# A change to a kernel

A Trainium2 kernel in raw Bass. Each change is traced through the code before it is run; then its result is given, and at the end why.

## The inputs

From the reference program:

~~~python
D_MODEL = 1024
BATCH = 1
SEQ = 512
DEPTH = 2
GRID_W = 64
CTX_LEN = 256
NORM_EPS = 1e-6
HEAD_DIM = D_MODEL // 16
GLA_HEADS = 4
GLA_DV = HEAD_DIM
GLA_DK = HEAD_DIM // 2
GLA_GATE_RANK = 16
GLA_TAU = 16.0
GLA_CHUNK = 64
NAT_HEADS = 4
NAT_DH = HEAD_DIM
NAT_WIN_R = 8
NAT_WIN_C = 16
DIFF_HEADS = 4
DIFF_DH = HEAD_DIM
Q_BLOCK = 128
ROPE_BASE = 10000.0
PEER_HEADS = 8
PEER_NKEYS = 128
PEER_EXPERTS = PEER_NKEYS * PEER_NKEYS
PEER_QDIM = 128
PEER_HALF = PEER_QDIM // 2
PEER_TOPK = 16
PEER_TOKEN_BLOCK = 128
GLA_WIDTH = GLA_HEADS * GLA_DV
NAT_WIDTH = NAT_HEADS * NAT_DH
DIFF_WIDTH = DIFF_HEADS * 2 * DIFF_DH
MIX_WIDTH = GLA_WIDTH + NAT_WIDTH + DIFF_WIDTH
PROJ_SIZES = (GLA_HEADS * GLA_DK, GLA_HEADS * GLA_DK, GLA_WIDTH, GLA_WIDTH, GLA_GATE_RANK, GLA_GATE_RANK,
              NAT_WIDTH, NAT_WIDTH, NAT_WIDTH, DIFF_WIDTH, DIFF_WIDTH, DIFF_WIDTH)
PROJ_WIDTH = sum(PROJ_SIZES)
kernel_name = "hybrid_gla_natten_diffattn_peer_dit"
def setup_inputs(seed: int = 0) -> dict:
    key = jax.random.key(seed)
    ks = jax.random.split(key, 21)
    D = D_MODEL
    def nrm(k, shape, s):
        return jax.random.normal(k, shape, jnp.float32) * s
    return {
        "x": nrm(ks[0], (BATCH, SEQ, D), 1.0),
        "c": nrm(ks[1], (BATCH, D), 1.0),
        "ctx": nrm(ks[2], (BATCH, CTX_LEN, D), 1.0),
        "c_ctx": nrm(ks[3], (D,), 1.0),
        "ada_w": nrm(ks[4], (DEPTH, D, 6 * D), 0.5 * D ** -0.5),
        "ada_b": nrm(ks[5], (DEPTH, 6 * D), 0.01),
        "norm1_g": 1.0 + nrm(ks[6], (DEPTH, D), 0.02),
        "norm2_g": 1.0 + nrm(ks[7], (DEPTH, D), 0.02),
        "w_in": nrm(ks[8], (DEPTH, D, PROJ_WIDTH), D ** -0.5),
        "gla_gate_up": nrm(ks[9], (DEPTH, 2, GLA_GATE_RANK, GLA_HEADS * GLA_DK), GLA_GATE_RANK ** -0.5),
        "gla_gate_b": 1.0 + nrm(ks[10], (DEPTH, 2, GLA_HEADS * GLA_DK), 0.1),
        "gla_norm_g": 1.0 + nrm(ks[11], (DEPTH, GLA_WIDTH), 0.02),
        "nat_rpb": nrm(ks[12], (DEPTH, NAT_HEADS, 2 * NAT_WIN_R - 1, 2 * NAT_WIN_C - 1), 0.1),
        "diff_lambda": nrm(ks[13], (DEPTH, 4, DIFF_DH), 0.1),
        "diff_norm_g": 1.0 + nrm(ks[14], (DEPTH, DIFF_WIDTH), 0.02),
        "w_out": nrm(ks[15], (DEPTH, MIX_WIDTH, D), MIX_WIDTH ** -0.5),
        "peer_wq": nrm(ks[16], (DEPTH, D, PEER_HEADS * PEER_QDIM), D ** -0.5),
        "peer_subkeys": nrm(ks[17], (DEPTH, 2, PEER_NKEYS, PEER_HALF), PEER_HALF ** -0.5),
        "peer_u": nrm(ks[18], (DEPTH, PEER_EXPERTS, D), D ** -0.5),
        "peer_v": nrm(ks[19], (DEPTH, PEER_EXPERTS, D), PEER_HEADS ** -0.5),
        "final_g": 1.0 + nrm(ks[20], (D,), 0.02),
    }
def setup_inputs(seed=0):
    import zlib
    import numpy as np
    out = dict(_drawn_inputs(seed))
    spreads = {}
    factors = {'ada_b': 3.184,
     'norm1_g': 5.821,
     'norm2_g': 15.387,
     'gla_gate_b': 5.074,
     'gla_norm_g': 8.0,
     'nat_rpb': 8.0,
     'diff_lambda': 5.866,
     'diff_norm_g': 37.867,
     'final_g': 8.747}
    for name, (base, spread) in spreads.items():
        noise = np.random.default_rng([zlib.crc32(name.encode()), seed]).standard_normal(out[name].shape)
        drawn = base * np.exp(spread * noise) if base else spread * noise
        out[name] = jnp.asarray(drawn.astype(out[name].dtype))
    for name, factor in factors.items():
        out[name] = (out[name] * factor).astype(out[name].dtype)
    return out
~~~

## The kernel

This version passes the check below. Parts that the changes do not touch are left out, as marked.

~~~python
from contextlib import ExitStack
from math import exp as _exp
import numpy as np
import concourse.bass as bass
from concourse import mybir
ALU = mybir.AluOpType
ACT = mybir.ActivationFunctionType
F32 = mybir.dt.float32
U8 = mybir.dt.uint8
U32 = mybir.dt.uint32
AX_X = mybir.AxisListType.X
P = 128
# ... lines 13 to 21 left out
GQ, GK, GV, GR, GG = 0, 128, 256, 512, 768
# ... lines 23 to 31 left out
PH, TOPK, NKEYS = 8, 16, 128
SLOTS = PH * TOPK
EXPERTS = NKEYS * NKEYS
RING = 8
# ... lines 36 to 63 left out
class Stage:
    def __init__(self, nc, name):
        self.nc, self.name, self.sems, self.gathers, self.stack = nc, name, [], [], ExitStack()
    def sem(self, name):
        s = self.stack.enter_context(self.nc.semaphore(f"{self.name}_{name}"))
        self.sems.append(s)
        return s
    def sb(self, name, shape, dt=F32):
        return self.stack.enter_context(self.nc.sbuf_tensor(f"{self.name}_{name}", shape, dt))
    def ps(self, name, shape):
        return self.stack.enter_context(self.nc.psum_tensor(f"{self.name}_{name}", shape, F32))
# ... lines 75 to 92 left out
    def link(ins):
        count[0] += 1
        ins.then_inc(sem, 1)
        eng.wait_ge(sem, count[0])
# ... lines 97 to 103 left out
def setup(nc, m):
    NC, RINGW = 12, 4
    with Stage(nc, "setup") as st:
# ... lines 107 to 111 left out
        acc = st.ps("acc", [P, 4, 512])
# ... lines 113 to 117 left out
        with nc.Block() as block:
# ... lines 119 to 148 left out
            def _(pe):
# ... lines 150 to 153 left out
                for c in range(NC):
# ... lines 155 to 157 left out
                    for k in range(KD):
                        mm = nc.tensor.matmul(acc[0:2, c % 4], m.silu[:, :, k], w[:, c % RINGW, k],
# ... lines 160 to 173 left out
def norm_modulate(nc, m, l, gain, which, t0, HT, st, block, ht, rows_of, H=None, after=None, squares=True):
# ... lines 175 to 242 left out
    def _(pe):
        for i, t in enumerate(tiles):
# ... lines 245 to 248 left out
            for k in range(KD):
                mm = nc.tensor.transpose(tr[:, i % 2, k // 4, (k % 4) * P:(k % 4 + 1) * P],
# ... lines 251 to 254 left out
def project(nc, m, l, HT, PR, scratch):
    last = l == DEPTH - 1
    WR, BANKS = 2, 4
    with Stage(nc, f"proj{l}") as st:
        w = st.sb("w", [P, WR, KD, 512])
        acc = st.ps("acc", [P, BANKS, 512])
# ... lines 261 to 264 left out
        with nc.Block() as block:
            def product(pe, i):
# ... lines 267 to 275 left out
                for k in range(KD):
                    mm = nc.tensor.matmul(acc[:, i % BANKS, 0:wd], HT[:, k, t * P:(t + 1) * P], w[:, c % WR, k, 0:wd],
# ... lines 278 to 304 left out
def build(nc, a, out, stop=None, keep=None):
# ... lines 306 to 313 left out
    with ExitStack() as ctx:
        def sb(name, shape, dt=F32):
            return ctx.enter_context(nc.sbuf_tensor(name, shape, dt))
# ... lines 317 to 321 left out
        m.ident = m.small[:, 0:P]
# ... lines 323 to 325 left out
        m.ug = [ctx.enter_context(nc.semaphore(f"u_rows{i}")) for i in range(RING)]
        m.vg = [ctx.enter_context(nc.semaphore(f"v_rows{i}")) for i in range(RING)]
# ... lines 328 to 333 left out
def layer(nc, m, l, stop):
    t0 = CT if l == DEPTH - 1 else 0
    with nc.sbuf_tensor(f"Y{l}", [P, NT, D], F32) as Y:
        with nc.sbuf_tensor(f"PR{l}", [P, NT, PROJ], F32) as PR:
            with nc.sbuf_tensor(f"HT{l}", [P, KD, TOK], F32) as HT:
# ... lines 339 to 361 left out
def gla(nc, m, l, PR, Y):
# ... lines 363 to 365 left out
    with ExitStack() as ctx:
        def sb(name, shape):
            return ctx.enter_context(nc.sbuf_tensor(f"gla{l}_{name}", shape, F32))
        QT, KT = sb("QT", [P, TOK]), sb("KT", [P, TOK])
        B = sb("B", [P, 2, NT, P + 1])
        QW = sb("QW", [P, 2, TOK])
        S = sb("S", [P, 2, NT, 256])
        gla_gates(nc, m, l, PR, QT, KT, B, QW, S, orders)
        gla_scores(nc, m, l, t0, PR, Y, QT, KT, B, QW, S, orders)
def gla_gates(nc, m, l, PR, QT, KT, B, QW, S, orders):
    with Stage(nc, f"gates{l}") as st:
# ... lines 377 to 381 left out
        U = st.sb("U", [P, 2, 256])
        tr = st.ps("tr", [P, 2, 512])
        Z = st.ps("Z", [P, 2, 1024])
        acc = st.ps("acc", [P, 2, 512])
# ... lines 386 to 391 left out
        with nc.Block() as block:
# ... lines 393 to 397 left out
            def _(pe):
                pe.wait_ge(small, 32)
                nc.tensor.transpose(acc[:, 0, 0:2], brow[:], m.small[0:2, 0:2]).then_inc(btr, 1)
                for t in range(NT):
# ... lines 402 to 407 left out
                    for d in range(2):
                        mm = nc.tensor.transpose(tr[0:16, t % 2, (2 + d) * P:(3 + d) * P],
# ... lines 410 to 500 left out
def gla_scores(nc, m, l, t0, PR, Y, QT, KT, B, QW, S, orders):
    tiles = [(d, t) for d in range(2) for t in range(t0, NT)]
    n_dir = NT - t0
    BANKS = 6
    POOL_HEADS = 2
    with Stage(nc, f"glascore{l}") as st:
# ... lines 507 to 510 left out
        A = st.sb("A", [P, 2, HEADS, P])
        sc = st.ps("sc", [P, BANKS, 512])
        O = st.ps("O", [P, 2, 512])
# ... lines 514 to 517 left out
        with nc.Block() as block:
# ... lines 519 to 525 left out
            def _(act):
                def decay(n):
# ... lines 528 to 531 left out
                    nc.scalar.activation(F, F, ACT.Exp, scale=-1.0 / TAU).then_inc(decays, 1)
# ... lines 533 to 543 left out
                for d in range(2):
                    act.wait_ge(loaded, 16 * (d + 1))
                    nc.scalar.activation(masks[:, d], levels[:], ACT.Copy).then_inc(masked, 1)
                    if d == 0:
                        diagonal(0)
                for n, (d, t) in enumerate(tiles):
# ... lines 550 to 553 left out
                    if d == 0:
                        act.wait_ge(outs, n + 1)
                        nc.scalar.activation(Y[:, t, 0:256], O[:, n % 2, 0:256], ACT.Copy).then_inc(ev0, 1)
            @block.gpsimd
            def _(pool):
                nc.gpsimd.memset(Q[:], 0.0).then_inc(zeroed, 1)
                pool.wait_ge(zeroed, 1)
                for n, (d, t) in enumerate(tiles):
# ... lines 562 to 564 left out
                    for h, rows in enumerate(head_rows[:POOL_HEADS]):
                        if n or h:
                            pool.wait_ge(qhat, POOL_HEADS * n + h)
                        nc.gpsimd.tensor_tensor(Q[rows, n % 2, 0:NLEV - 1, h], K[rows, n % 3],
                                                bcast(QT[rows, t * P:(t + 1) * P], 1, NLEV - 1), ALU.mult).then_inc(qhat, 1)
                    pool.wait_ge(qown, n + 1)
                    pool.wait_ge(qhat, POOL_HEADS * (n + 1))
                    nc.gpsimd.tensor_tensor(K[:, n % 3], K[:, n % 3], bcast(KT[:, t * P:(t + 1) * P], 1, NLEV - 1),
                                            ALU.mult).then_inc(khat, 1)
            @block.tensor
            def _(pe):
                def output(n):
# ... lines 577 to 582 left out
                    for h in range(HEADS):
                        mm = nc.tensor.matmul(O[:, n % 2, 64 * h:64 * h + 64], A[:, n % 2, h], PR[:, t, GV + 64 * h:GV + 64 * h + 64],
                                              start=False, stop=h == HEADS - 1, skip_group_check=True)
                    mm.then_inc(outs, 1)
# ... lines 587 to 600 left out
            def _(dve):
# ... lines 602 to 620 left out
                def evacuate(n):
                    d, t = tiles[n]
                    if d == 1:
# ... lines 624 to 626 left out
                        nc.vector.tensor_tensor(Y[:, t, 0:256], Y[:, t, 0:256], O[:, n % 2, 0:256], ALU.add).then_inc(ev1, 1)
# ... lines 628 to 632 left out
                for n, (d, t) in enumerate(tiles):
                    if n >= 2:
                        dve.wait_ge(outs, n - 1)
                    for lv in range(NLEV):
# ... lines 637 to 640 left out
                        if lv == 0:
                            nc.vector.tensor_tensor(A[:, n % 2], src, mask, ALU.mult).then_inc(cps, 1)
# ... lines 643 to 656 left out
def attention(nc, m, l, PR, Y, kind):
# ... lines 658 to 670 left out
    with Stage(nc, f"{kind}{l}") as st:
        QT, KT = st.sb("QT", [P, CQ, 2, TOK]), st.sb("KT", [P, CQ, TOK])
        E = st.sb("E", [P, 2, maps, TOK])
        AT = st.sb("AT", [P, 2, TOK])
        stat = st.sb("stat", [P, 3, 16])
        S = st.ps("S", [P, 2, 1024])
        tr = st.ps("tr", [P, 2, 512])
        O = st.ps("O", [P, 2, 512])
        names = ("prep", "evq", "evk", "scores", "negs", "exps", "sums", "chain", "probs", "trs", "eva", "evb", "outs",
                 "oev")
        prep, evq, evk, scores, negs, exps, sums, chain, probs, trs, eva, evb, outs, oev = (st.sem(x) for x in names)
        loads, zeroed = st.sem("loads"), st.sem("zeroed")
        if diff:
# ... lines 684 to 687 left out
            lams, lexp = st.sem("lams"), st.sem("lexp")
        else:
# ... lines 690 to 697 left out
            g_gains, g_silus, g_chain, g_mean, g_root = (st.sem(x) for x in ("ggains", "gsilus", "gchain", "gmean", "groot"))
            rotary, biases, biased, pchain = st.sem("rotary"), st.sem("biases"), st.sem("biased"), st.sem("pchain")
        with nc.Block() as block:
            @block.sync
            def _(sp):
# ... lines 703 to 709 left out
                for half in range(2):
                    for h in range(HEADS):
                        src = bass.AP(row.tensor, (l * HEADS + h) * 15 * GRID_W * P + GRID_W - 1, [[P - 1, GRID_W], [GRID_W * P, 15], [1, GRID_W]])
                        sp.dma_start(bias[GRID_W * half:GRID_W * half + GRID_W, h, half:half + 15], src).then_inc(biases, 16)
            @block.gpsimd
            def _(pool):
# ... lines 716 to 720 left out
                for h in range(HEADS):
                    nc.gpsimd.tensor_tensor(b[:, h], b[:, h], bcast(m.window, 1, 14), ALU.add).then_inc(biased, 1)
# ... lines 723 to 737 left out
            def _(pe):
                for t in range(NT):
# ... lines 740 to 742 left out
                    for c in range(CQ):
                        mm = nc.tensor.transpose(S[:, t % 2, 512 + c * P:512 + (c + 1) * P], PR[:, t, k0 + c * P:k0 + (c + 1) * P], m.ident)
                    for c in range(CQ if t >= tq else 0):
                        mm = nc.tensor.transpose(S[:, t % 2, c * P:(c + 1) * P], PR[:, t, q0 + c * P:q0 + (c + 1) * P], m.ident)
                    mm.then_inc(prep, 1)
# ... lines 748 to 750 left out
                def score(u):
                    t, h = units[u]
                    for j in range(maps):
# ... lines 754 to 756 left out
                        c, half = (h, j) if diff else (h // 2, h % 2)
                        q = QT[:, c, half, t * P:(t + 1) * P]
                        for a, b in ((0, 512), (512, TOK)) if wide[u] else ((0, CTX),):
                            mm = nc.tensor.matmul(S[:, g % 2, a:b], q, KT[:, c, a:b], start=True, stop=True)
                        mm.then_inc(scores, 1)
                def output(u):
# ... lines 763 to 769 left out
                    for c in range(nk):
                        mm = nc.tensor.matmul(O[:, u % 2, 0:dv], AT[:, u % 2, c * P:(c + 1) * P],
                                              PR[:, c, v0 + h * dv:v0 + (h + 1) * dv], start=c == 0, stop=c == nk - 1)
                    mm.then_inc(outs, 1)
                score(0)
                for u, (t, h) in enumerate(units):
# ... lines 776 to 782 left out
                    for c in range(keys[u] // P):
                        mm = nc.tensor.transpose(tr[:, c // 4, (c % 4) * P:(c % 4 + 1) * P], E[:, u % 2, 0, c * P:(c + 1) * P], m.ident)
                    mm.then_inc(trs, 1)
# ... lines 786 to 789 left out
            def _(act):
# ... lines 791 to 804 left out
                def exponentials(u):
# ... lines 806 to 809 left out
                    for j in range(maps):
# ... lines 811 to 813 left out
                        if diff or not wide[u]:
                            nc.scalar.activation(E[:, s, j, 0:nk], S[:, g % 2, 0:nk], ACT.Exp, bias=neg,
                                                 accum_out=stat[:, r, 4 + j:5 + j]).then_inc(exps, 1)
                        else:
                            nc.scalar.activation(E[:, s, 0, 0:CTX], S[:, g % 2, 0:CTX], ACT.Exp, bias=neg,
                                                 accum_out=stat[:, r, 4:5])
                            nc.scalar.activation(E[:, s, 0, CTX:TOK], SB[:, s], ACT.Exp, bias=neg,
                                                 accum_out=stat[:, r, 5:6]).then_inc(exps, 1)
                def final(u):
# ... lines 823 to 828 left out
                    nc.scalar.activation(sq[:, 0:dv], O[:, u % 2, 0:dv], ACT.Square, scale=factor,
                                         accum_out=rstat[:, 0, u:u + 1]).then_inc(oev, 1)
                exponentials(0)
                for u in range(N):
# ... lines 833 to 838 left out
                    nc.scalar.activation(AT[:, u % 2, 0:n], tr[:, 0, 0:n], ACT.Copy).then_inc(eva, 1)
# ... lines 840 to 850 left out
            def _(dve):
# ... lines 852 to 858 left out
                if diff:
# ... lines 860 to 862 left out
                    nc.vector.tensor_tensor_reduce(out=sq[:, 64:128], in0=lam[:, 2], in1=lam[:, 3], scale=1.0, scalar=0.0,
                                                   op0=ALU.mult, op1=ALU.add, accum_out=lamv[:, 1:2]).then_inc(lams, 1)
# ... lines 865 to 867 left out
                def maxima(u):
                    t, h = units[u]
                    s, r, nk = u % 2, u % 3, keys[u]
                    for j in range(maps):
# ... lines 872 to 880 left out
                        link(nc.vector.tensor_tensor_reduce(
                            out=SB[:, s], in0=S[:, g % 2, CTX:TOK], in1=bias[:, h, first:first + 8].rearrange("p r c -> p (r c)"),
                            scale=1.0, scalar=stat[:, r, 2:3], op0=ALU.add, op1=ALU.max, accum_out=stat[:, r, 3:4]))
                        nc.vector.tensor_scalar(stat[:, r, 0:1], stat[:, r, 3:4], -1.0, None, ALU.mult).then_inc(negs, 1)
                def combine(u):
# ... lines 886 to 889 left out
                    if diff:
# ... lines 891 to 893 left out
                        nc.vector.scalar_tensor_tensor(out=E[:, s, 0, 0:nk], in0=E[:, s, 1, 0:nk], scalar=stat[:, r, 10:11],
                                                       in1=E[:, s, 0, 0:nk], op0=ALU.mult, op1=ALU.add).then_inc(probs, 1)
# ... lines 896 to 900 left out
                def final(u):
                    t, h = units[u]
                    dve.wait_ge(outs, u + 1)
                    nc.vector.tensor_scalar(Y[:, t, y0 + h * dv:y0 + (h + 1) * dv], O[:, u % 2, 0:dv], stat[:, u % 3, 8:9],
                                            None, ALU.mult).then_inc(oev, 1)
                done = None if diff else linker(dve, g_chain)
                def gla_output(step):
# ... lines 908 to 910 left out
                    elif step == 1:
                        done(nc.vector.tensor_reduce(g_stat[:, 0, 0:n], g_sq[:, tq:NT].rearrange("p t (h v) -> p (t h) v", v=64),
                                                     AX_X, ALU.add))
                    elif step == 2:
                        nc.vector.tensor_scalar(g_stat[:, 1, 0:n], g_stat[:, 0, 0:n], 1.0 / 64, EPS, ALU.mult, ALU.add).then_inc(g_mean, 1)
                    elif step == 3:
                        dve.wait_ge(g_gains, 16)
                        done(nc.vector.tensor_tensor(o, o, bcast(g_gain[:], 1, n_out), ALU.mult))
                    elif step == 4:
                        dve.wait_ge(g_silus, 1)
                        done(nc.vector.tensor_tensor(o, o, g_silu[:, tq:NT], ALU.mult))
# ... lines 922 to 924 left out
                    else:
                        for i in range(n_out):
                            oh = Y[:, tq + i, 0:256].rearrange("p (h v) -> p h v", v=64)
                            nc.vector.tensor_tensor(oh, oh, stretch(g_stat[:, 3, i * HEADS:(i + 1) * HEADS].rearrange(
                                "p (h o) -> p h o", o=1), 64), ALU.mult)
# ... lines 930 to 949 left out
def out_project(nc, m, l, t0, Y):
# ... lines 951 to 953 left out
    with Stage(nc, f"out{l}") as st:
        w = st.sb("w", [P, KD, D])
        gate = st.sb("gate", [P, 2, D])
        YT = st.sb("YT", [P, KD, TOK])
        part = st.sb("part", [P, 2, 512])
        tr = st.ps("tr", [P, 2, 2, 512])
        acc = st.ps("acc", [P, 4, 512])
        gain, junk = st.sb("gain", [P, 512]), st.sb("junk", [P, D])
        squared = st.sem("squared")
        gains, means, roots, chain, normed = (st.sem(x) for x in ("gains", "means", "roots", "chain", "normed"))
        ws, gates, trs, ev0, ev1, prods, scaled, added = (st.sem(x) for x in (
            "w", "gates", "trs", "ev0", "ev1", "prods", "scaled", "added"))
        with nc.Block() as block:
# ... lines 967 to 973 left out
            def _(pe):
                for i, t in enumerate(tiles):
# ... lines 976 to 978 left out
                    for k in range(KD):
                        if k == KD // 2:
                            pe.wait_ge(normed, i + 1)
                        mm = nc.tensor.transpose(tr[:, i % 2, k // 4, (k % 4) * P:(k % 4 + 1) * P],
                                                 Y[:, t, k * P:(k + 1) * P], m.ident)
                    mm.then_inc(trs, 1)
                pe.wait_ge(ws, 16)
                for i, t in enumerate(tiles):
                    pe.wait_ge(ev0, i + 1)
                    pe.wait_ge(ev1, i + 1)
                    for half in range(2):
                        j = 2 * i + half
                        if j >= 4:
                            pe.wait_ge(scaled, j - 3)
                        for k in range(KD):
                            mm = nc.tensor.matmul(acc[:, j % 4], YT[:, k, t * P:(t + 1) * P], w[:, k, half * 512:(half + 1) * 512],
                                                  start=k == 0, stop=k == KD - 1)
                        mm.then_inc(prods, 1)
            @block.scalar
            def _(act):
                act.wait_ge(means, 1)
                nc.scalar.activation(rstat[:, 2, 0:n], rstat[:, 1, 0:n], ACT.Sqrt).then_inc(roots, 1)
                for i, t in enumerate(tiles):
                    act.wait_ge(trs, i + 1)
                    nc.scalar.activation(YT[:, 0:4, t * P:(t + 1) * P], tr[:, i % 2, 0].rearrange("p (k n) -> p k n", n=P),
                                         ACT.Copy).then_inc(ev0, 1)
                for i, t in enumerate(tiles):
# ... lines 1006 to 1008 left out
                    nc.scalar.activation(junk[:], m.X[:, t], ACT.Square, accum_out=m.ssq[:, t:t + 1]).then_inc(squared, 1)
            @block.vector
            def _(dve):
                link = linker(dve, chain)
                nc.vector.tensor_scalar(rstat[:, 1, 0:n], rstat[:, 0, 0:n], 1.0 / 128, EPS, ALU.mult, ALU.add).then_inc(means, 1)
                dve.wait_ge(gains, 16)
                link(nc.vector.tensor_scalar(gain[:], gain[:], 1.0 - lam_init(l), None, ALU.mult))
# ... lines 1016 to 1022 left out
                for i, t in enumerate(tiles):
                    for h in range(HEADS):
                        o = Y[:, t, 512 + h * 128:640 + h * 128]
                        ins = nc.vector.scalar_tensor_tensor(out=o, in0=o, scalar=rstat[:, 3, i * HEADS + h:i * HEADS + h + 1],
                                                             in1=gain[:, h * 128:(h + 1) * 128], op0=ALU.mult, op1=ALU.mult)
# ... lines 1028 to 1032 left out
                for i, t in enumerate(tiles):
                    for half in range(2):
                        j = 2 * i + half
# ... lines 1036 to 1038 left out
                        nc.vector.tensor_tensor(part[:, j % 2], acc[:, j % 4], gate[:, 0 if t < CT else 1, half * 512:(half + 1) * 512],
                                                ALU.mult).then_inc(scaled, 1)
            @block.gpsimd
            def _(pool):
                for i, t in enumerate(tiles):
                    for half in range(2):
                        j = 2 * i + half
                        x = m.X[:, t, half * 512:(half + 1) * 512]
                        pool.wait_ge(scaled, j + 1)
                        nc.gpsimd.tensor_tensor(x, x, part[:, j % 2], ALU.add).then_inc(added, 1)
def finish(nc, m, out):
    with Stage(nc, "finish") as st:
        g, junk, stat, y = st.sb("g", [P, D]), st.sb("junk", [P, D]), st.sb("stat", [P, 4, LT]), st.sb("y", [P, LT, D])
        rows, ssq, mean, root, inv, ys, stored = (st.sem(x) for x in ("rows", "ssq", "mean", "root", "inv", "y", "stored"))
        with nc.Block() as block:
# ... lines 1054 to 1061 left out
            def _(act):
                for t in range(LT):
                    if t:
                        act.wait_ge(ssq, t)
                    nc.scalar.activation(junk[:], m.X[:, CT + t], ACT.Square, accum_out=stat[:, 0, t:t + 1]).then_inc(ssq, 1)
# ... lines 1067 to 1069 left out
            def _(dve):
                dve.wait_ge(ssq, LT)
                nc.vector.tensor_scalar(stat[:, 1], stat[:, 0], 1.0 / D, EPS, ALU.mult, ALU.add).then_inc(mean, 1)
# ... lines 1073 to 1076 left out
                for t in range(LT):
                    nc.vector.scalar_tensor_tensor(out=y[:, t], in0=m.X[:, CT + t], scalar=stat[:, 3, t:t + 1], in1=g[:],
                                                   op0=ALU.mult, op1=ALU.mult).then_inc(ys, 1)
def peer(nc, m, l, t0):
    with ExitStack() as ctx:
        def sb(name, shape, dt=F32):
            return ctx.enter_context(nc.sbuf_tensor(f"peer{l}_{name}", shape, dt))
        H = sb("H", [P, NT, D])
        QT = sb("QT", [P, PH, (NT + 1) * P])
        sub = sb("sub", [P, NKEYS])
        s = Model()
        s.QT, s.sub, s.H = QT, sub, H
        s.val, s.idx = sb("val", [P, 2, PH, TOPK]), sb("idx", [P, 2, PH, TOPK], U32)
        s.top, s.pos = sb("top", [P, PH, TOPK]), sb("pos", [P, PH, TOPK], U32)
        s.rest, s.cand = sb("rest", [P, 2, NKEYS]), sb("cand", [P, 256])
        s.idxf, s.part, s.partf = sb("idxf", [P, 2, PH, TOPK]), sb("part", [P, 2, SLOTS], U32), sb("partf", [P, 2, SLOTS])
        s.hot, s.sel = sb("hot", [P, SLOTS, TOPK]), sb("sel", [P, 3, SLOTS])
        s.soft, s.sums = sb("soft", [P, SLOTS]), sb("sums", [P, 2, PH])
        s.expert, s.gate = sb("expert", [P, 2, SLOTS], U32), sb("gate", [P, 2, SLOTS])
        s.iota = m.iota
        with nc.sbuf_tensor(f"H2T{l}", [P, KD, TOK], F32) as HT:
            peer_queries(nc, m, l, t0, HT, s)
# ... lines 1099 to 1105 stand in the diff
        if t0 < CT:
            peer_tiles(nc, m, l, 0, CT, 1, s)
        peer_tiles(nc, m, l, CT, NT, 0, s)
def peer_queries(nc, m, l, t0, HT, s):
    spans = [(t0 * P, t0 * P + 256), (t0 * P + 256, TOK)]
    work = [(h, a, b) for a, b in spans for h in range(PH)]
    SEARCH_AT = [3, 7, 10, 12] if t0 == 0 else [3, 7, 11, 15]
    SOFT_AFTER = 13 if t0 == 0 else 15
    with Stage(nc, f"query{l}") as st:
        w = st.sb("w", [P, KD, D])
        rows = st.sb("rows", [NKEYS, 2, 64])
        scratch = st.sb("scratch", [P, 6, D])
        acc = st.ps("acc", [P, 2, 512])
        ps = st.ps("keys", [P, 2, 512])
        sems = search_sems(st)
        ws = [st.sem("w0"), st.sem("w1")]
        ht = st.sem("ht0"), st.sem("ht1")
        keys, trs, turned, prods = (st.sem(x) for x in ("keys", "trs", "turned", "prods"))
        with nc.Block() as block:
# ... lines 1125 to 1132 left out
            def _(pe):
                pe.wait_ge(keys, 16)
                nc.tensor.transpose(ps[:, 0, 0:NKEYS], rows[:].rearrange("n s d -> n (s d)"), m.ident).then_inc(trs, 1)
                for i, (h, a, b) in enumerate(work):
                    if i in SEARCH_AT:
                        step = SEARCH_AT.index(i)
                        pe.wait_ge(turned, 1)
                        key_scores(nc, pe, s, sems, ps, step, s.QT[:, :, t0 * P:(t0 + 1) * P], 2 * step + 2)
# ... lines 1141 to 1146 left out
                    for k in range(KD):
                        mm = nc.tensor.matmul(acc[:, i % 2, 0:b - a], w[:, k, h * P:(h + 1) * P], HT[:, k, a:b],
                                              start=k == 0, stop=k == KD - 1)
                    mm.then_inc(prods, 1)
            @block.scalar
            def _(act):
                for i, (h, a, b) in enumerate(work):
                    act.wait_ge(prods, i + 1)
                    nc.scalar.activation(s.QT[:, h, a:b], acc[:, i % 2, 0:b - a], ACT.Copy).then_inc(sems.queries, 1)
# ... lines 1156 to 1158 left out
            def _(dve):
# ... lines 1160 to 1162 left out
                nc.vector.tensor_copy(s.sub[:], ps[:, 0, 0:NKEYS]).then_inc(turned, 1)
                for h in range(PH):
                    search(nc, dve, link, s, sems, ps, h)
                select(nc, dve, link, s, sems, l, 0, 0)
def key_scores(nc, pe, s, sems, ps, step, queries, ready):
# ... lines 1168 to 1170 left out
    for n in range(2 * step, 2 * step + 2):
        j, h = divmod(n, PH)
        for half in range(2):
            rows = slice(64 * half, 64 * half + 64)
            mm = nc.tensor.matmul(ps[:, half, n % 2 * NKEYS:(n % 2 + 1) * NKEYS], queries[rows, h, j * P:(j + 1) * P],
                                  s.sub[rows], start=True, stop=True)
    mm.then_inc(sems.keyed, 1)
def search(nc, dve, link, s, sems, ps, n):
    h = n % PH
# ... lines 1180 to 1182 left out
    for half in range(2):
        ins = nc.vector.max(val[:, half, 0:8], ps[:, half, cols])
    link(ins)
    for half in range(2):
        nc.vector.max_index(idx[:, half, 0:8], val[:, half, 0:8], ps[:, half, cols])
        ins = nc.vector.match_replace(s.rest[:, half], val[:, half, 0:8], ps[:, half, cols], NEG)
    ins.then_inc(sems.searched, 1)
    dve.wait_ge(sems.searched, n + 1)
    for half in range(2):
        ins = nc.vector.max(val[:, half, 8:16], s.rest[:, half])
    link(ins)
    for half in range(2):
        nc.vector.max_index(idx[:, half, 8:16], val[:, half, 8:16], s.rest[:, half])
    cand = s.cand[:].rearrange("p (i j) -> p i j", j=TOPK)
    link(nc.vector.tensor_tensor(cand, stretch(val[:, 0].rearrange("p (i o) -> p i o", o=1), TOPK), bcast(val[:, 1], 1, TOPK), ALU.add))
# ... lines 1198 to 1203 left out
def select(nc, dve, link, s, sems, l, j, place):
    largest = s.top[:, :, 0:1]
    nc.vector.tensor_tensor(s.soft[:].rearrange("p (h k) -> p h k", k=TOPK), s.top[:], stretch(largest, TOPK),
# ... lines 1207 to 1212 left out
    for half in range(2):
        link(nc.vector.tensor_tensor(s.hot[:], stretch(s.partf[:, half].rearrange("p (n o) -> p n o", o=1), TOPK),
                                     bcast(s.iota, 1, SLOTS), ALU.is_equal))
        hot = s.hot[:].rearrange("p (h k) j -> p h k j", h=PH)
        link(nc.vector.tensor_tensor(hot, hot, bcast(s.idxf[:, half], 2, TOPK), ALU.mult))
        link(nc.vector.tensor_reduce(s.sel[:, half], s.hot[:], AX_X, ALU.add))
    link(nc.vector.scalar_tensor_tensor(out=s.sel[:, 2], in0=s.sel[:, 0], scalar=float(NKEYS), in1=s.sel[:, 1],
                                        op0=ALU.mult, op1=ALU.add))
    dve.wait_ge(sems.soft, j + 1)
    soft = s.soft[:].rearrange("p (h k) -> p h k", k=TOPK)
    link(nc.vector.tensor_reduce(s.sums[:, 0], soft, AX_X, ALU.add))
    link(nc.vector.reciprocal(s.sums[:, 1], s.sums[:, 0]))
    link(nc.vector.tensor_tensor(s.gate[:, place].rearrange("p (h k) -> p h k", k=TOPK), soft,
                                 stretch(s.sums[:, 1].rearrange("p (h o) -> p h o", o=1), TOPK), ALU.mult))
    nc.vector.tensor_scalar(s.expert[:, place], s.sel[:, 2], float(l * EXPERTS), None, ALU.add).then_inc(sems.chosen, 1)
# ... lines 1228 to 1231 left out
def search_sems(st):
    sems = Model()
    sems.queries, sems.keyed, sems.searched, sems.shifted, sems.soft, sems.chosen, sems.chain = (
        st.sem(x) for x in ("queries", "keyed", "searched", "shifted", "soft", "chosen", "chain"))
    return sems
def peer_tiles(nc, m, l, first, end, stream, s):
    with Stage(nc, f"gate{l}_{stream}") as st:
        gates = st.sem("gates")
        with nc.Block() as block:
            @block.sync
            def _(sp):
                sp.dma_start(s.G[:], row_bcast(mod_row(m, l, stream, 5))).then_inc(gates, 16)
                sp.wait_ge(gates, 16)
    u_rows, v_rows = (m.a[n].rearrange("l e d -> (l e) d") for n in ("peer_u", "peer_v"))
    more = l + 1 < DEPTH
    CHUNKS, CW = 8, 256
    MOD_AT, MOD_ADD = [2, 3, 4, 5, 9, 10, 11, 12], [6, 13]
# ... lines 1249 to 1262 stand in the diff
            with nc.Block() as block:
                @block.gpsimd
                def _(pool):
                    for h in range(NH + 1):
                        if h == PH:
                            pool.wait_ge(sems.chosen, 1)
                        for k in range(TOPK):
                            if h < NH:
                                n = h * TOPK + k
                                if n >= RING:
                                    pool.wait_ge(dots, n - RING + 1)
                                pool.indirect_dma_start(s.U[:, n % RING], None, u_rows, bass.IndirectOffsetOnAxis(
                                    ap=s.expert[:, n // SLOTS, n % SLOTS:n % SLOTS + 1], axis=0)).then_inc(ug[n % RING], 16)
                            if h:
                                n = (h - 1) * TOPK + k
                                if n >= RING:
                                    pool.wait_ge(sums, n - RING + 1)
                                pool.indirect_dma_start(s.V[:, n % RING], None, v_rows, bass.IndirectOffsetOnAxis(
                                    ap=s.expert[:, n // SLOTS, n % SLOTS:n % SLOTS + 1], axis=0)).then_inc(vg[n % RING], 16)
                    for done in ug + vg:
                        pool.wait_ge(done, 16 * (2 * SLOTS // RING))
# ... lines 1284 to 1289 left out
                                sp.wait_ge(modded, i)
                            sp.dma_start(s.ada[:], w[:, :, bass.ds(t * (CHUNKS * CW // 2) + i * CW, CW)]).then_inc(adas, 16)
                            if i % 4 == 0:
                                if i:
                                    sp.wait_ge(stored, 16 * (i // 4))
                                for row in range(2):
                                    sp.dma_start(s.rows[row:row + 1], b[:, bass.ds(t * (CHUNKS * CW // 2) + i * CW, 4 * CW)]).then_inc(rows_in, 16)
                            if i % 4 == 3:
                                sp.wait_ge(added, i // 4 + 1)
                                sp.dma_start(m.mods[l + 1][:, bass.ds(t * (CHUNKS * CW // 2) + (i - 3) * CW, 4 * CW)],
                                             s.rows[:]).then_inc(stored, 16)
                        sp.wait_ge(stored, 16 * (CHUNKS // 4))
                @block.scalar
                def _(act):
                    nc.scalar.activation(s.h[:], s.H[:, bass.ds(t, 2), :], ACT.Copy).then_inc(h_now, 1)
                    nc.scalar.activation(s.q[:], s.QT[:, :, bass.ds((t + 1) * P, 2 * P)], ACT.Copy).then_inc(sems.queries, 1)
# ... lines 1306 to 1317 stand in the diff
                                                 ACT.Gelu_apprx_tanh).then_inc(gelus, 1)
                @block.tensor
                def _(pe):
                    for h in range(NH + 1):
                        if h in STEPS:
                            key_scores(nc, pe, s, sems, ps, STEPS[h], s.q, 1)
                        if more and h in MOD_AT:
                            i = MOD_AT.index(h)
                            pe.wait_ge(adas, 16 * (i + 1))
                            if i >= 4 and i % 2 == 0:
                                pe.wait_ge(added, 1)
                            for k in range(KD):
# ... lines 1330 to 1360 stand in the diff
                        gate = s.gate[:, h // PH, (h % PH) * TOPK:(h % PH + 1) * TOPK]
                        dve.wait_ge(gelus, h + 1)
                        nc.vector.tensor_tensor(s.w[:, cols], gate, s.gelu[:, cols], ALU.mult).then_inc(weights, 1)
                        if h in STEPS:
# ... lines 1365 to 1371 stand in the diff
                            dve.wait_ge(modded, 4 * (i + 1))
                            dve.wait_ge(rows_in, 32 * (i + 1))
                            nc.vector.tensor_tensor(s.rows[:], s.rows[:], mod[0:2].rearrange("p a b -> p (a b)"), ALU.add).then_inc(added, 1)
                    add_out(1)
def kernel(**inputs):
    import numpy as _np
    import concourse.bacc as _bacc
    from concourse import mybir as _mybir
    from concourse.bass_utils import run_bass_kernel_spmd as _run
    nc = _bacc.Bacc("TRN2", target_bir_lowering=False, num_devices=1)
    arrays, args = {}, {}
    for name, a in list(inputs.items()) + list(shape_constants().items()):
        a = _np.ascontiguousarray(a)
        arrays[f"in_{name}_dram"] = a
        args[name] = nc.dram_tensor(f"in_{name}_dram", a.shape, _mybir.dt.from_np(a.dtype), kind="ExternalInput").ap()
# ... lines 1387 to 1390 left out
~~~

## The check

Each version is built for the chip and then run in the instruction-level simulator with its race detector on. The run must end, and the outputs must be finite and agree with the reference within bounds. A version can fail by a data race, a semaphore race, a deadlock, NaN or inf, wrong values, a read of memory that it has not written, or a refusal by the build. The simulator fills memory that was never written with NaN and refuses most reads of bytes that still belong to an earlier tile. The race detector takes semaphore waits and drains, with what follows from them, as order. Queue order serves between TensorE's matmuls and transposes, except in the row-tile case below; on another engine it does not order a compute instruction's write after an earlier compute instruction's read, whatever the distance. It also counts as data races, when nothing orders them, two engines on one PSUM bank and 32-partition quadrant, reads included; two matmuls from different row tiles of one tiling mode into one bank and quadrant; and two Pool instructions in which different Q7 cores both read or both write the same 16 partitions, the cores being counted from each operand's start partition. A wait on an engine's compute instruction covers its earlier compute instructions. Most reads of SBUF or PSUM bytes last written under another tensor's name are refused, padding included.

## Change 1, to the kernel above

~~~diff
--- before.py
+++ after.py
@@ -1099,7 +1099,6 @@
         s.h, s.q = sb("h", [P, 2, D]), sb("q", [P, PH, 2 * P])
         s.dots, s.gelu, s.w = sb("dots", [P, 2 * SLOTS]), sb("gelu", [P, 2 * SLOTS]), sb("w", [P, 2 * SLOTS])
         s.U, s.V = sb("U", [P, RING, D]), sb("V", [P, RING, D])
-        s.diag = sb("diag", [P, 4, P])
         s.G, s.part_out = sb("G", [P, D]), sb("partout", [P, D])
         if l + 1 < DEPTH:
             s.ada, s.rows = sb("ada", [P, KD, 256]), sb("adarows", [2, 2 * 512])
@@ -1249,14 +1248,12 @@
     with nc.Fori(first // 2, end // 2) as pair:
         t = pair * 2
         with Stage(nc, f"tile{l}_{stream}") as st:
-            acc = st.ps("acc", [P, 2, 2, 512])
             ps = st.ps("keys", [P, 2, 512])
             mod = st.ps("mod", [P, 2, 512])
             sems = search_sems(st)
             ug, vg = m.ug, m.vg
             st.gathers = ug + vg
-            h_now, dots, gelus, weights, diags, sums, scaled = (st.sem(x) for x in (
-                "hnow", "dots", "gelus", "weights", "diags", "vsums", "scaled"))
+            h_now, dots, gelus, weights, sums = (st.sem(x) for x in ("hnow", "dots", "gelus", "weights", "vsums"))
             adas, rows_in, modded, added, stored = (st.sem(x) for x in ("adas", "rowsin", "modded", "added", "stored"))
             NH = 2 * PH
             STEPS = {h: h % PH + h // PH * (PH // 2) for h in range(NH) if h % PH < PH // 2}
@@ -1306,12 +1303,6 @@
                     for h in range(NH + 1):
                         if h % PH == PH // 2 + 1:
                             softmax_exp(nc, act, s, sems, h // PH)
-                        if h:
-                            act.wait_ge(weights, h)
-                            for n in range((h - 1) * TOPK, h * TOPK):
-                                if n >= 4:
-                                    act.wait_ge(sums, n - 3)
-                                nc.scalar.activation(s.diag[:, n % 4], m.ident, ACT.Copy, scale=s.w[:, n:n + 1]).then_inc(diags, 1)
                         if h < NH:
                             act.wait_ge(dots, TOPK * (h + 1))
                             nc.scalar.activation(s.gelu[:, h * TOPK:(h + 1) * TOPK], s.dots[:, h * TOPK:(h + 1) * TOPK],
@@ -1330,31 +1321,35 @@
                                 mm = nc.tensor.matmul(mod[0:2, i // 2 % 2, i % 2 * CW:i % 2 * CW + CW], m.silu[:, :, k], s.ada[:, k],
                                                       start=k == 0, stop=k == KD - 1)
                             mm.then_inc(modded, 1)
-                        if h:
-                            for n in range((h - 1) * TOPK, h * TOPK):
-                                pe.wait_ge(diags, n + 1)
-                                pe.wait_ge(vg[n % RING], 16 * (n // RING + 1))
-                                for half in range(2):
-                                    mm = nc.tensor.matmul(acc[:, n // SLOTS, half], s.diag[:, n % 4],
-                                                          s.V[:, n % RING, 512 * half:512 * half + 512],
-                                                          start=n % SLOTS == 0, stop=n % SLOTS == SLOTS - 1)
-                                mm.then_inc(sums, 1)
                 @block.vector
                 def _(dve):
                     link = linker(dve, sems.chain)
+                    def weigh_row(n):
+                        dve.wait_ge(vg[n % RING], 16 * (n // RING + 1))
+                        dve.wait_ge(weights, n // TOPK + 1)
+                        if n % SLOTS == 0:
+                            nc.vector.tensor_scalar(s.part_out[:], s.V[:, n % RING], s.w[:, n:n + 1], None, ALU.mult).then_inc(sums, 1)
+                        else:
+                            nc.vector.scalar_tensor_tensor(out=s.part_out[:], in0=s.V[:, n % RING], scalar=s.w[:, n:n + 1],
+                                                           in1=s.part_out[:], op0=ALU.mult, op1=ALU.add).then_inc(sums, 1)
+                        dve.wait_ge(sums, n + 1)
                     def add_out(j):
-                        dve.wait_ge(sums, SLOTS * (j + 1))
-                        link(nc.vector.tensor_tensor(s.part_out[:], acc[:, j].rearrange("p a b -> p (a b)"), s.G[:], ALU.mult))
+                        link(nc.vector.tensor_tensor(s.part_out[:], s.part_out[:], s.G[:], ALU.mult))
                         x = m.X[:, bass.ds(t + j, 1), :]
                         link(nc.vector.tensor_tensor(x, x, s.part_out[:].rearrange("p (o d) -> p o d", o=1), ALU.add))
                     dve.wait_ge(h_now, 1)
-                    for h in range(NH):
+                    for h in range(NH + 1):
                         for k in range(TOPK):
                             n = h * TOPK + k
-                            dve.wait_ge(ug[n % RING], 16 * (n // RING + 1))
-                            nc.vector.tensor_tensor_reduce(out=s.U[:, n % RING], in0=s.U[:, n % RING], in1=s.h[:, n // SLOTS],
-                                                           scale=1.0, scalar=0.0, op0=ALU.mult, op1=ALU.add,
-                                                           accum_out=s.dots[:, n:n + 1]).then_inc(dots, 1)
+                            if h < NH:
+                                dve.wait_ge(ug[n % RING], 16 * (n // RING + 1))
+                                nc.vector.tensor_tensor_reduce(out=s.U[:, n % RING], in0=s.U[:, n % RING], in1=s.h[:, n // SLOTS],
+                                                               scale=1.0, scalar=0.0, op0=ALU.mult, op1=ALU.add,
+                                                               accum_out=s.dots[:, n:n + 1]).then_inc(dots, 1)
+                            if h:
+                                weigh_row(n - TOPK)
+                        if h == NH:
+                            break
                         if h in STEPS:
                             search(nc, dve, link, s, sems, ps, 2 * STEPS[h])
                         cols = slice(h * TOPK, (h + 1) * TOPK)
@@ -1365,7 +1360,7 @@
                             search(nc, dve, link, s, sems, ps, 2 * STEPS[h] + 1)
                         if h % PH == PH // 2:
                             select(nc, dve, link, s, sems, l, h // PH, 1 - h // PH)
-                        if h == PH + 1:
+                        if h == PH:
                             add_out(0)
                         if more and h in MOD_ADD:
                             i = MOD_ADD.index(h)
~~~

### Trace

1. The hunks in order.
 - Hunk 1 drops SBUF tensor `s.diag` [P, 4, P].
 - Hunk 2 drops PSUM `acc` (4 banks) and semaphores `diags`, `scaled`. `ps` and `mod` (2 banks each) stay and may sit in other banks.
 - Hunk 3 drops ACT's diagonal copies with their waits on `weights` and `sums`.
 - Hunk 4 drops PE's row products with their waits on `diags` and `vg`. It adds DVE `weigh_row`, which accumulates into `s.part_out`, increments `sums` and waits on `vg`, `weights` and `sums`. It also rewrites `add_out` and the DVE loop, now `range(NH + 1)` with a break.
 - Hunk 5 moves `add_out(0)` from `h == PH + 1` to `h == PH`.

2. Row indices. `NH` = 16, `TOPK` = 16, `SLOTS` = 128, `RING` = 8. In DVE trip h, n = 16h + k, and `weigh_row(n - TOPK)` handles rows 16(h-1) to 16(h-1)+15.
 - Trip 0 weighs nothing. Trip 1 weighs 0 to 15, trip 8 weighs 112 to 127, trip 9 weighs 128 to 143, and trip 16 weighs 240 to 255.
 - In trip 16 the `if h < NH` skips the dot, so n = 256 never indexes `s.dots`. The break then leaves before `cols` and `s.gate` could go out of range.

3. Is `add_out(0)` now too early at `h == PH`? It stands after the k loop of trip 8, when row 127 has been added and `dve.wait_ge(sums, n + 1)` has reached 128. Row 128 comes in trip 9 and restarts the sum, since 128 % 128 == 0. The old position, after trip 9, would have mixed tile 1 into the sum; the new one takes exactly rows 0 to 127. `add_out(1)` follows row 255. Values agree with the former identity-scaled products, sum over n of w[n]·V[n], in fp32.

4. Who writes `s.part_out` before each read? Row 0 uses `tensor_scalar` with `out=s.part_out[:]` and no read of it, and row 128 does the same. Every other row reads it as `in1` and writes it in place.
 - Each instruction increments `sums` by 1 and DVE then waits for n + 1, so read after write and write after read are both covered by a wait. The Trainium skill says the DRAIN does not make a same-engine read-after-write safe; here the wait is present at every row.
 - Both operations of `add_out` are wrapped in `link`, which does `ins.then_inc(sem, 1)` and `eng.wait_ge(sem, count[0])`. Row 128's write therefore comes after the m.X addition has read the buffer. The first operation's read of row 127 is covered by `sums` >= 128.

5. Is `s.w` ready? Trip h-1 writes columns 16(h-1) to 16h-1 with `.then_inc(weights, 1)`. Row 0 waits `weights` >= 1, row 127 waits 8, and row 255 waits 16. DVE wrote them in trips 0, 7 and 15, always earlier in its own program. So no wait refers to a later DVE instruction, and no column is rewritten within the pass.

6. V ring. Row n lands in slot n % 8 and the reader waits `vg[n % RING]` >= 16(n // 8 + 1): row 0 waits 16, row 8 waits 32, row 255 waits 512.
 - Pool's gather of row 8 waits `sums` >= 1, incremented by the DVE read of row 0 on completion. Row 255's gather waits 248, meaning row 247 was read.
 - Can two gathers in flight share a `vg` semaphore? Row n + 8 is issued only after `sums` >= n + 1, and row n was weighed after its full 16 arrived. One gather at a time per semaphore, so no count can be met by a different increment.

7. Does the single DVE stream close a cycle with Pool? Pool issues U(n), then V(n-16); DVE does dot(n), then weigh(n-16).
 - Trip 0: U 0 to 7 go freely, U8 waits `dots` >= 1. DVE dots proceed as rows arrive.
 - Trip 1: U16 waits `dots` >= 9, available from trip 0; V0 needs nothing. U24 waits `dots` >= 17, which needs dot 16, which needs U16. V8 then waits `sums` >= 1, given after dot 16, V0 and `weights` >= 1.
 - Trip 8: Pool waits `sems.chosen` >= 1, given by `select` in DVE trip 4, which needs only U up to row 79 and V up to row 63.
 - Trip 16: V240 waits `sums` >= 233, from DVE trip 15. The order closes without a cycle.

8. ACT without diagonals. Gelu h waits `dots` >= 16(h + 1); DVE then waits `gelus` >= h + 1 before its weights. In trip 4, DVE waits for gelu 4, then runs `select`, which waits `sems.soft`. ACT reaches `softmax_exp` at h = 5, right after gelu 4 and before gelu 5. For the second tile the pair is trips 12 and 13. The body of `softmax_exp` is left out, but nothing ahead of it on ACT now waits for `weights`, so the chain has one fewer dependence.

9. PE without row products can run ahead. Does that let `key_scores` overwrite `ps` while DVE searches? The opening lines of `key_scores` are left out. The same function in `peer_queries` serves DVE searches with no row products between, and its other PE waits there are not tied to V rows; whether its guard sits inside cannot be read from printed lines. `search` increments `searched` after its last `ps` read, offering the needed count. No printed line shows that the removed waits were that guard.
 - `mod`: i = 4 starts with `pe.wait_ge(added, 1)`, from the DVE read of `mod` in trip 6, before bank 0 of `mod` is rewritten. i = 6, for bank 1, does the same. DVE's trip 6 waits `modded` >= 4, produced by PE h = 2 to 5. No step there needs a later DVE trip: the searches of steps 0 to 3 lie in trips 0 to 3.

10. `select` in trip 12 writes place 0 of `s.expert`. Gathers still reading it? U and V of rows 0 to 127 use place 0; DVE waited for V row 127's completion in trip 8, and for U row 127 in trip 7. Place 1, written in trip 4, is read by Pool only after `sems.chosen` >= 1. This closes.

11. Legality and space. `scalar_tensor_tensor` has two SBUF inputs [P, D] and an [P, 1] pointer, all starting at partition 0, so the quadrants match. The output is SBUF fp32. `tensor_scalar` with a pointer and `None` takes the form used elsewhere. SBUF and PSUM usage shrink. The banks `ps` and `mod` occupy are written by matmuls under their own names before DVE reads them, whatever their addresses.

12. Next pass of `nc.Fori`. Pool ends by waiting 16·32 = 512 on all gather semaphores, and DVE ends on linked operations. The Block and Stage then close as for the `ug` semaphores DVE already used; the removed semaphores have no remaining printed user.

13. Weighing. The riskiest new access is the in-place chain on `s.part_out` together with the earlier `add_out(0)`; it is closed by `dve.wait_ge(sums, n + 1)`, by `link`, and by row 127 falling in trip 8. The residue is PE's greater freedom in step 9, resting on unseen lines of a shared function. The forecast is a pass.

Verdict before the run: it passes the check (chance of passing: 88 in 100).

### Result

The version passed the check. It also gave the right result on a Trainium2 chip.

## Why change 1 passed

A near version failed with a data race:

~~~text
RaceCondition: Single-core race (core 0)
READ(peer0_w) without proper synchronization with prior op WRITE(peer0_w) which is DVE instruction #1291, but this READ is only synchronized with DVE instructions through #1290.
Prior Instruction I-8668 : DVE TensorTensor wait:S[tile0_1_gelus]>=6 out=[dt.float32@peer0_w_set+80:[[256, 128], [1, 16]]] in=[dt.float32@peer0_gate_set+80:[[256, 128], [1, 16]], dt.float32@peer0_gelu_set+80:[[256, 128], [1, 16]]] op=AluOpType.mult  update:S[tile0_1_weights]++1
[cut]
~~~

From that version to this one:

~~~diff
--- before.py
+++ after.py
@@ -1327,4 +1327,5 @@
                     def weigh_row(n):
                         dve.wait_ge(vg[n % RING], 16 * (n // RING + 1))
+                        dve.wait_ge(weights, n // TOPK + 1)
                         if n % SLOTS == 0:
                             nc.vector.tensor_scalar(s.part_out[:], s.V[:, n % RING], s.w[:, n:n + 1], None, ALU.mult).then_inc(sums, 1)
~~~

The place where this could most easily have broken is the read of `s.w[:, n:n + 1]` in `weigh_row`. DVE now reads columns that DVE itself wrote. Before, ACT read them after `act.wait_ge(weights, h)`.

What holds it is `dve.wait_ge(weights, n // TOPK + 1)`. The Trainium skill's Vector engine page states the rule: without a semaphore, DRAIN does not make a same-engine read-after-write safe. It measured a [P, 1] scalar operand read stale.

The near version lacks only that line. Its message blames the write at `peer0_w_set+80`, after `gelus` >= 6: trip h = 5, columns 80 to 95. The reader is likely row 80, in trip 6, the first `weigh_row` after that write.

Trip 5 is the first trip that exposes it. In trips 0 to 3 `search` follows the `weights` write, and in trip 4 `select` does; their waits on later DVE instructions cover the write. After trip 5's write no printed line makes DVE wait on it before row 80: a dot and a `vg` wait come between. That matches "only synchronized with DVE instructions through #1290", with the write being #1291.

The `s.part_out` chain holds separately, by `dve.wait_ge(sums, n + 1)` and `link`.

The trace in hindsight. The forecast was right. Step 5 decided it: it ties the `s.w` columns to `weights` >= 1, 8 and 16 for rows 0, 127 and 255, and those counts recompute. It says DVE wrote them earlier in its own program but does not say that this order alone would fail; the rule appears in step 4, applied to `s.part_out`. Step 13 ranks that chain as riskiest, while the near version broke at `s.w`.

One sentence of step 3 is false: the old position of `add_out(0)`, after trip 9, would not have mixed tile 1 into the sum, because row 128 restarts `s.part_out`; it would have read rows 128 to 143 alone, with tile 0's sum lost. The new position is still right. Step 8 rested on the left-out body of `softmax_exp`, and step 9 on the left-out opening of `key_scores`. The pass settles both for the checker; the chip's right result is one run.

To carry over. When a change moves the consumer of an SBUF operand from another engine onto VectorE, where its producer also runs, check that a semaphore wait still covers each producer write before the first read, above all in loop trips where no other wait follows the write.
